# A change to a kernel

A Trainium2 kernel in Tile. Each change is traced through the code before it is run; then its result is given, and at the end why.

## The inputs

From the reference program:

~~~python
D_MODEL = 1024
BATCH = 1
SEQ = 512
DEPTH = 2
HEAD_DIM = 64
HA = 8
DIL_PATTERNS = ((128, 1), (512, 4), (2048, 16))
HB = 4
C_CONV = 512
CONV_K = 31
D_FF = 2816
N_BUCKETS = 32
REL_MAX_DIST = 2048
BLK = 128
MIX_W = 512
A_W = HA * HEAD_DIM
B_W = HB * 2 * HEAD_DIM
IN_W = 3 * A_W + 3 * B_W + 2 * C_CONV
N_BRANCH = 3
EPS = 1e-6
NEG = -1e30
kernel_name = "hybrid_gated_dilated_diff_conformer_block"
_drawn_inputs = setup_inputs
def setup_inputs(seed: int = 0) -> dict:
    key = jax.random.key(seed)
    ks = jax.random.split(key, 20)
    def nrm(k, shape, scale):
        return jax.random.normal(k, shape, jnp.float32) * scale
    D = D_MODEL
    return {
        "x": nrm(ks[0], (BATCH, SEQ, D), 1.0),
        "c": nrm(ks[1], (BATCH, D), 1.0),
        "rel_bias": nrm(ks[2], (N_BUCKETS, HA + HB), 0.2),
        "w_ada": nrm(ks[3], (DEPTH, D, 9 * D), 0.5 * D ** -0.5),
        "b_ada": nrm(ks[4], (DEPTH, 9 * D), 0.02),
        "norm_g": 1.0 + nrm(ks[5], (DEPTH, 3, D), 0.02),
        "w_ffn_in": nrm(ks[6], (DEPTH, 2, D, 2 * D_FF), D ** -0.5),
        "w_ffn_out": nrm(ks[7], (DEPTH, 2, D_FF, D), D_FF ** -0.5),
        "w_in": nrm(ks[8], (DEPTH, D, IN_W), D ** -0.5),
        "qk_gain": 1.0 + nrm(ks[9], (DEPTH, 6, HEAD_DIM), 0.02),
        "lambda_vec": nrm(ks[10], (DEPTH, 4, HEAD_DIM), 0.1),
        "subln_g": 1.0 + nrm(ks[11], (DEPTH, 2 * HEAD_DIM), 0.02),
        "conv_w": nrm(ks[12], (DEPTH, CONV_K, C_CONV), CONV_K ** -0.5),
        "conv_b": nrm(ks[13], (DEPTH, C_CONV), 0.02),
        "conv_ln_g": 1.0 + nrm(ks[14], (DEPTH, C_CONV), 0.02),
        "conv_ln_b": nrm(ks[15], (DEPTH, C_CONV), 0.02),
        "w_branch": nrm(ks[16], (DEPTH, N_BRANCH, MIX_W, D), MIX_W ** -0.5),
        "w_gate": nrm(ks[17], (DEPTH, D, N_BRANCH * D), D ** -0.5),
        "b_gate": nrm(ks[18], (DEPTH, N_BRANCH * D), 0.02),
        "w_out": nrm(ks[19], (DEPTH, D, D), D ** -0.5),
    }
def setup_inputs(seed=0):
    import zlib
    import numpy as np
    out = dict(_drawn_inputs(seed))
    spreads = {}
    factors = {'rel_bias': 3.77,
     'norm_g': 7.26,
     'qk_gain': 8.0,
     'lambda_vec': 8.0,
     'subln_g': 35.401,
     'conv_b': 22.649,
     'conv_ln_g': 42.166,
     'conv_ln_b': 42.043,
     'b_gate': 8.0}
    for name, (base, spread) in spreads.items():
        noise = np.random.default_rng([zlib.crc32(name.encode()), seed]).standard_normal(out[name].shape)
        drawn = base * np.exp(spread * noise) if base else spread * noise
        out[name] = __import__('jax').numpy.asarray(drawn.astype(out[name].dtype))
    for name, factor in factors.items():
        out[name] = (out[name] * factor).astype(out[name].dtype)
    return out
~~~

## The kernel

This version passes the check below.

~~~python
import math
from collections import deque
from contextlib import ExitStack
import numpy as np
import concourse.bacc as _bacc
import concourse.bass as bass
import concourse.tile as tile
from concourse import mybir
from concourse.bass_utils import run_bass_kernel_spmd
from concourse.masks import make_identity
F32 = mybir.dt.float32
F32R = mybir.dt.float32r
I32 = mybir.dt.int32
AF = mybir.ActivationFunctionType
ALU = mybir.AluOpType
AX = mybir.AxisListType
P = 128
T = 512
D = 1024
KD = 8
L = 2
FT = 22
GROUPS = ((0, 8), (8, 15), (15, 22))
HA = 8
HB = 4
NH = HA + HB
TAPS = 31
EPS = 1e-6
NEG = -1e30
HALF = (slice(0, 256), slice(256, 512))
FULL = slice(0, 512)
PO_BADA = 0
PO_NORM = 72
PO_BGATE = 96
PO_CONVW = 120
PO_CONVB = 244
PO_LNG = 248
PO_LNB = 252
PO_QA = 256
PO_KA = 257
PO_QB = 258
PO_KB = 259
PO_SUB = 260
NPAR = 261
PITCH = 768
def t5_bucket(dist):
    d = np.maximum(dist.astype(np.float32), np.float32(1.0))
    large = 16 + (np.log(d / np.float32(16)) / np.float32(math.log(2048 / 16))
                  * np.float32(16)).astype(np.int32)
    return np.where(dist < 16, dist, np.minimum(large, 31))
def distance_tables():
    d = 511 - np.arange(640)
    oh = np.zeros((32, 640), np.float32)
    ok = d >= 0
    oh[t5_bucket(np.maximum(d, 0))[ok], np.nonzero(ok)[0]] = 1.0
    count = np.where(ok, (d <= 128).astype(int) + (d % 4 == 0) + (d % 16 == 0), 0)
    add = np.zeros((NH, 640), np.float32)
    add[:HA] = np.where(count > 0, np.log(np.maximum(count, 1)), NEG).astype(np.float32)
    add[HA:] = np.where(ok, 0.0, NEG).astype(np.float32)
    return oh, add
class Trunk:
    def __init__(self, tc, ctx, io):
        self.tc = tc
        self.nc = tc.nc
        self.io = io
        E = ctx.enter_context
        self.cp = E(tc.tile_pool(name="const", bufs=1))
        self.wp = E(tc.tile_pool(name="weights", bufs=1))
        self.ap_ = E(tc.tile_pool(name="acts", bufs=1))
        self.pp = E(tc.tile_pool(name="psum", bufs=1, space=bass.MemoryType.PSUM))
        self.uid = 0
    def name(self, s):
        self.uid += 1
        return f"{s}_{self.uid}"
    def t2k(self, s="t"):
        return self.ap_.tile([P, T], F32, tag="t2k", name=self.name(s), bufs=5)
    def t4k(self, shape, dt, s="t"):
        return self.ap_.tile(shape, dt, tag="t4k", name=self.name(s), bufs=10)
    def small(self, n, s="sm", dt=F32):
        return self.ap_.tile([P, n], dt, tag=f"small{n}", name=self.name(s), bufs=5)
    def act_pair(self, s):
        return (self.ap_.tile([P, T], F32R, tag="ah", name=self.name(s + "h"), bufs=12),
                self.ap_.tile([P, T], F32R, tag="al", name=self.name(s + "l"), bufs=12))
    def bank(self, tag):
        return self.pp.tile([P, T], F32, tag=tag, name=self.name(tag),
                            bufs={"mm": 4, "s": 2, "t": 1, "o": 1}[tag])
    def wunit(self, src, n):
        nc = self.nc
        raw = self.wp.tile([P, 1024], F32, tag="wraw", name=self.name("wr"), bufs=3)
        hi = self.wp.tile([P, 1024], F32R, tag="whi", name=self.name("wh"), bufs=3)
        lo = self.wp.tile([P, 1024], F32R, tag="wlo", name=self.name("wl"), bufs=3)
        r = raw[:, :n]
        if len(src.shape) == 3:
            r = r.rearrange("p (a b) -> p a b", b=src.shape[2])
        nc.sync.dma_start(r, src)
        nc.scalar.activation(hi[:, :n], raw[:, :n], AF.Copy)
        nc.vector.tensor_tensor(lo[:, :n], raw[:, :n], hi[:, :n].bitcast(F32), op=ALU.subtract)
        return hi, lo
    def split(self, dst, src):
        hi, lo = dst
        self.nc.scalar.activation(hi, src, AF.Copy)
        self.nc.vector.tensor_tensor(lo, src, hi.bitcast(F32), op=ALU.subtract)
    def mm(self, ps, w, wcol, a, start, stop, rng=FULL):
        nc = self.nc
        ah, al = a
        nc.tensor.matmul(ps[:, rng], w[0][:, wcol], ah[:, rng], start=start, stop=False)
        nc.tensor.matmul(ps[:, rng], w[1][:, wcol], ah[:, rng], start=False, stop=False)
        nc.tensor.matmul(ps[:, rng], w[0][:, wcol], al[:, rng], start=False, stop=stop)
    def mmk(self, ps, w, acts, ks, first, last, rng=FULL, base=0):
        for k in ks:
            self.mm(ps, w, slice((k - base) * P, (k - base + 1) * P), acts[k],
                    k == first, k == last, rng)
    def rsqrt(self, v, n):
        nc = self.nc
        y = self.small(n, "rs")
        nh = self.small(n, "nh")
        t = self.small(n, "rt")
        nc.vector.tensor_scalar(y.bitcast(I32), v.bitcast(I32), 1, None, op0=ALU.logical_shift_right)
        nc.vector.tensor_scalar(y.bitcast(I32), y.bitcast(I32), -1.0, float(0x5F3759DF),
                                op0=ALU.mult, op1=ALU.add)
        nc.vector.tensor_scalar(nh, v, -0.5, None, op0=ALU.mult)
        for _ in range(3):
            nc.vector.tensor_tensor(t, y, y, op=ALU.mult)
            nc.vector.tensor_tensor(t, t, nh, op=ALU.mult)
            nc.vector.scalar_tensor_tensor(y, t, 1.5, y, op0=ALU.add, op1=ALU.mult)
        return y
    def token_sum(self, tiles, toks, scale, eps):
        nc = self.nc
        po = self.bank("o")
        n = len(toks)
        for c, t in enumerate(toks):
            for j, a in enumerate(tiles):
                nc.tensor.matmul(po[:, c:c + 1], a[:, t * P:(t + 1) * P], self.ones[:, 0:1],
                                 start=j == 0, stop=j == len(tiles) - 1)
        v = self.small(n, "ts")
        nc.vector.tensor_scalar(v, po[:, 0:n], scale, eps, op0=ALU.mult, op1=ALU.add)
        return v
    def token_bcast(self, col, toks):
        pb = self.bank("t")
        for c, t in enumerate(toks):
            self.nc.tensor.matmul(pb[:, t * P:(t + 1) * P], col[:, c:c + 1].to_broadcast([P, P]),
                                  self.ident, start=True, stop=True)
        return pb
    def setup(self):
        nc, io, cp = self.nc, self.io, self.cp
        self.x = [cp.tile([P, T], F32, name=f"x{k}") for k in range(KD)]
        for k in range(KD):
            nc.sync.dma_start(self.x[k], io["x"][:, k, :])
        self.h = [(cp.tile([P, T], F32R, name=f"hh{k}"), cp.tile([P, T], F32R, name=f"hl{k}"))
                  for k in range(KD)]
        self.acc = cp.tile([P, T], F32, name="ssq")
        self.ident = cp.tile([P, P], F32, name="ident")
        make_identity(nc, self.ident)
        self.ones = cp.tile([P, 2], F32, name="ones")
        nc.vector.memset(self.ones, 1.0)
        self.par = cp.tile([P, L, NPAR], F32, name="par")
        nc.sync.dma_start(self.par, io["par"])
        self.mod = [cp.tile([P, 72], F32, name=f"mod{l}") for l in range(L)]
        self.shift = [cp.tile([P, 24], F32, name=f"shift{l}") for l in range(L)]
        self.amp = [cp.tile([P, 24], F32, name=f"amp{l}") for l in range(L)]
        self.res = [cp.tile([P, 24], F32, name=f"res{l}") for l in range(L)]
    def p(self, l, o, n=1):
        return self.par[:, l, o:o + n]
    def tables(self):
        nc, io, cp = self.nc, self.io, self.cp
        oh = self.t4k([P, 1024], F32, "oh")
        nc.sync.dma_start(oh[:32, 0:640], io["onehot"])
        nc.sync.dma_start(oh[:32, 640:640 + NH], io["rel_bias"])
        rv = self.t4k([P, 1024], F32, "rv")
        nc.sync.dma_start(rv[:NH, 0:640], io["addtab"])
        for a, n in ((0, 512), (512, 128)):
            ps = self.bank("mm")
            nc.tensor.matmul(ps[:NH, 0:n], oh[:32, 640:640 + NH], oh[:32, a:a + n],
                             start=True, stop=True)
            nc.vector.tensor_tensor(rv[:NH, a:a + n], rv[:NH, a:a + n], ps[:NH, 0:n], op=ALU.add)
        nc.sync.dma_start(io["rvec"], rv[:NH, 0:640])
        for h in range(NH):
            b = io["bias"][h, :, 0:640]
            nc.sync.dma_start(bass.AP(tensor=b.tensor, offset=b.offset, ap=[[PITCH + 1, P], [1, 640]]),
                              io["rvec"][h:h + 1, :].to_broadcast([P, 640]))
        lv = self.t4k([P, 1024], F32, "lv")
        nc.sync.dma_start(lv[:, 0:512], bass.AP(tensor=io["lambda_vec"].tensor, offset=0,
                                                ap=[[0, P], [1, 512]]))
        s = self.small(4, "ls")
        for l in range(L):
            for j in range(2):
                a = l * 256 + j * 128
                nc.vector.scalar_tensor_tensor(lv[:, 512 + a:512 + a + 64], lv[:, a:a + 64], 1.0,
                                               lv[:, a + 64:a + 128], op0=ALU.mult, op1=ALU.mult,
                                               accum_out=s[:, 2 * l + j:2 * l + j + 1])
        e = self.small(4, "le")
        nc.scalar.activation(e, s, AF.Exp)
        self.neglam = cp.tile([P, L], F32, name="neglam")
        self.gcol = cp.tile([P, L, 3], F32, name="gcol")
        for l in range(L):
            lam_init = 0.8 - 0.6 * math.exp(-0.3 * l)
            nc.vector.tensor_tensor(self.neglam[:, l:l + 1], e[:, 2 * l + 1:2 * l + 2],
                                    e[:, 2 * l:2 * l + 1], op=ALU.subtract)
            nc.vector.tensor_scalar(self.neglam[:, l:l + 1], self.neglam[:, l:l + 1], -lam_init,
                                    None, op0=ALU.add)
            nc.vector.tensor_scalar(self.gcol[:, l, 0:1], self.p(l, PO_QA), 0.125, None, op0=ALU.mult)
            nc.vector.tensor_scalar(self.gcol[:, l, 1:2], self.p(l, PO_QB), 0.125, None, op0=ALU.mult)
            nc.vector.tensor_scalar(self.gcol[:, l, 2:3], self.p(l, PO_SUB), 1.0 - lam_init, None,
                                    op0=ALU.mult)
    def cond(self):
        nc = self.nc
        cb = self.t4k([P, D], F32, "cb")
        nc.sync.dma_start(cb, bass.AP(tensor=self.io["c"].tensor, offset=0, ap=[[0, P], [1, D]]))
        nc.scalar.activation(cb, cb, AF.Silu)
        return cb
    def ada(self, cb, l, e):
        nc = self.nc
        w = self.t4k([P, D], F32, "ada")
        nc.sync.dma_start(w, self.io["w_ada"][l, e])
        nc.vector.scalar_tensor_tensor(w, w, 1.0, cb, op0=ALU.mult, op1=ALU.mult,
                                       accum_out=self.mod[l][:, e:e + 1])
    def ada_done(self, l, s, kind, ks=(0, KD)):
        nc = self.nc
        a, b = ks
        m0 = (3 * s + kind) * 8
        m = self.mod[l][:, m0 + a:m0 + b]
        o = slice(8 * s + a, 8 * s + b)
        bias = self.p(l, PO_BADA + m0 + a, b - a)
        if kind == 0:
            nc.vector.tensor_tensor(self.shift[l][:, o], m, bias, op=ALU.add)
        elif kind == 1:
            nc.vector.tensor_tensor(m, m, bias, op=ALU.add)
            nc.vector.scalar_tensor_tensor(self.amp[l][:, o], m, 1.0,
                                           self.p(l, PO_NORM + 8 * s + a, b - a),
                                           op0=ALU.add, op1=ALU.mult)
        else:
            nc.vector.tensor_tensor(self.res[l][:, o], m, bias, op=ALU.add)
            if s != 1:
                nc.vector.tensor_scalar(self.res[l][:, o], self.res[l][:, o], 0.5, None, op0=ALU.mult)
    def ada_jobs(self, l, kinds):
        jobs = []
        for s, kind in kinds:
            for k in range(KD):
                jobs.append(lambda cb, s=s, kind=kind, k=k: self.ada(cb, l, (3 * s + kind) * 8 + k))
            last = jobs.pop()
            jobs.append(lambda cb, last=last, s=s, kind=kind: (last(cb), self.ada_done(l, s, kind)))
        return deque(jobs)
    def ssq(self, k, rng):
        nc = self.nc
        if k == 0:
            nc.scalar.activation(self.acc[:, rng], self.x[k][:, rng], AF.Square)
            return
        sq = self.t2k("sq")
        nc.scalar.activation(sq[:, rng], self.x[k][:, rng], AF.Square)
        nc.vector.tensor_tensor(self.acc[:, rng], self.acc[:, rng], sq[:, rng], op=ALU.add)
    def norm_rstd(self, toks):
        v = self.token_sum([self.acc], toks, 1.0 / D, EPS)
        return self.token_bcast(self.rsqrt(v, len(toks)), toks)
    def norm_h(self, l, s, k, pb, rng):
        nc = self.nc
        hx = self.t2k("hx")
        a = self.amp[l][:, 8 * s + k:8 * s + k + 1]
        b = self.shift[l][:, 8 * s + k:8 * s + k + 1]
        hi, lo = self.h[k]
        nc.vector.scalar_tensor_tensor(hx[:, rng], self.x[k][:, rng], a, pb[:, rng],
                                       op0=ALU.mult, op1=ALU.mult)
        nc.scalar.activation(hi[:, rng], hx[:, rng], AF.Identity, bias=b)
        nc.vector.scalar_tensor_tensor(lo[:, rng], hx[:, rng], b, hi[:, rng].bitcast(F32),
                                       op0=ALU.add, op1=ALU.subtract)
    def norm_half(self, l, s, hf):
        pb = self.norm_rstd((2 * hf, 2 * hf + 1))
        for k in range(KD):
            self.norm_h(l, s, k, pb, HALF[hf])
    def residual(self, l, s, d, ps, rng, stats):
        self.nc.vector.scalar_tensor_tensor(self.x[d][:, rng], ps[:, rng],
                                            self.res[l][:, 8 * s + d:8 * s + d + 1],
                                            self.x[d][:, rng], op0=ALU.mult, op1=ALU.add)
        if stats == "norm":
            self.ssq(d, rng)
        elif stats == "out":
            self.nc.sync.dma_start(self.io["out"][:, d, rng], self.x[d][:, rng])
    def tail(self, l, s, unit, acts, ks, base, stats, nxt):
        a, b = ks
        late = b - 1
        w0, w1 = unit(0), unit(1)
        p0, p1 = self.bank("mm"), self.bank("mm")
        self.mmk(p0, w0, acts, range(a, late), a, late, base=base)
        self.mmk(p1, w1, acts, range(a, late), a, late, base=base)
        self.mmk(p0, w0, acts, (late,), a, late, base=base)
        self.residual(l, s, 0, p0, FULL, stats)
        self.mmk(p1, w1, acts, (late,), a, late, base=base)
        self.residual(l, s, 1, p1, FULL, stats)
        whole = KD - 2 if stats else KD
        for d in range(2, whole):
            w = unit(d)
            ps = self.bank("mm")
            self.mmk(ps, w, acts, range(a, b), a, late, base=base)
            self.residual(l, s, d, ps, FULL, stats)
        if whole < KD:
            ws = [unit(d) for d in (6, 7)]
            pss = [self.bank("mm") for _ in ws]
            for hf in range(2):
                for i in range(2):
                    self.mmk(pss[i], ws[i], acts, range(a, b), a, late, HALF[hf], base=base)
                    self.residual(l, s, 6 + i, pss[i], HALF[hf], stats)
                if nxt:
                    nxt(hf)
    def ffn(self, l, f, ada, stats, nxt, first=None):
        nc, io = self.nc, self.io
        s = 2 * f
        cb = self.cond() if ada else None
        acts = {}
        start = 0
        def finish(m, pg, pu):
            sl = self.t2k("sil")
            nc.scalar.activation(sl, pg, AF.Silu)
            nc.vector.tensor_tensor(sl, sl, pu, op=ALU.mult)
            acts[m] = self.act_pair("a")
            self.split(acts[m], sl)
        def unit(g):
            a, b = GROUPS[g]
            return lambda d: self.wunit(io[f"w_down{g}"][l, f, d], (b - a) * P)
        if first:
            start = 3
            banks = [self.bank(t) for t in ("mm", "mm", "mm", "mm", "s", "s")]
            for k in range(KD):
                w = first(k, cb)
                for j in range(6):
                    self.mm(banks[j], w, slice(j * P, (j + 1) * P), self.h[k], k == 0, k == KD - 1)
            for m in range(3):
                finish(m, banks[2 * m], banks[2 * m + 1])
        pend = None
        for m in range(start, FT):
            gw = self.wunit(io["w_ffn_in"][l, f, m, 0], 1024)
            uw = self.wunit(io["w_ffn_in"][l, f, m, 1], 1024)
            pg, pu = self.bank("mm"), self.bank("mm")
            for hf in (HALF if m == 0 else (FULL,)):
                self.mmk(pg, gw, self.h, range(KD), 0, KD - 1, hf)
                self.mmk(pu, uw, self.h, range(KD), 0, KD - 1, hf)
            finish(m, pg, pu)
            for _ in range(4):
                if ada:
                    ada.popleft()(cb)
            if pend is not None:
                g = pend
                for d in range(KD):
                    w = unit(g)(d)
                    ps = self.bank("mm")
                    a, b = GROUPS[g]
                    self.mmk(ps, w, acts, range(a, b), a, b - 1, base=a)
                    self.residual(l, s, d, ps, FULL, None)
                pend = None
            for g in range(2):
                if m == GROUPS[g][1] - 1:
                    pend = g
        self.tail(l, s, unit(2), acts, GROUPS[2], GROUPS[2][0], stats, nxt)
    def conv_in(self, l):
        nc, io = self.nc, self.io
        self.up = []
        for j in range(4):
            w1 = self.wunit(io["w_u"][l, j], 1024)
            w2 = self.wunit(io["w_u"][l, 4 + j], 1024)
            p1, p2 = self.bank("mm"), self.bank("mm")
            for hf in (HALF if j == 0 else (FULL,)):
                self.mmk(p2, w2, self.h, range(KD), 0, KD - 1, hf)
                self.mmk(p1, w1, self.h, range(KD), 0, KD - 1, hf)
            u = self.ap_.tile([P, T + TAPS - 1], F32, tag="z", name=self.name("u"), bufs=8)
            nc.gpsimd.memset(u[:, 0:TAPS - 1], 0.0)
            sg = self.t2k("sg")
            nc.scalar.activation(sg, p2, AF.Sigmoid)
            nc.vector.tensor_tensor(u[:, TAPS - 1:], sg, p1, op=ALU.mult)
            self.up.append(u)
    def ztile(self, s):
        t = self.ap_.tile([P, T + TAPS - 1], F32, tag="z", name=self.name(s), bufs=8)
        return t[:, 0:T]
    def conv_jobs(self, l):
        nc = self.nc
        self.ca = [self.ztile("ca") for _ in range(4)]
        jobs = []
        def tap(j, i):
            w = self.p(l, PO_CONVW + j * TAPS + i)
            if i == 0:
                nc.vector.tensor_scalar(self.ca[j], self.up[j][:, 0:T], w, self.p(l, PO_CONVB + j),
                                        op0=ALU.mult, op1=ALU.add)
            else:
                nc.vector.scalar_tensor_tensor(self.ca[j], self.up[j][:, i:i + T], w, self.ca[j],
                                               op0=ALU.mult, op1=ALU.add)
        for j in range(4):
            for i in range(TAPS):
                jobs.append(lambda j=j, i=i: tap(j, i))
        return deque(jobs)
    def conv_out(self, l):
        nc = self.nc
        ca = self.ca
        toks = range(4)
        mean = self.token_sum(ca, toks, 1.0 / 512, 0.0)
        pb = self.token_bcast(mean, toks)
        sqs = []
        for j in range(4):
            nc.vector.tensor_tensor(ca[j], ca[j], pb, op=ALU.subtract)
            sq = self.t2k("sq")
            nc.scalar.activation(sq, ca[j], AF.Square)
            sqs.append(sq)
        v = self.token_sum(sqs, toks, 1.0 / 512, EPS)
        pb = self.token_bcast(self.rsqrt(v, 4), toks)
        y = []
        for j in range(4):
            g, b = self.p(l, PO_LNG + j), self.p(l, PO_LNB + j)
            nc.vector.tensor_tensor(ca[j], ca[j], pb, op=ALU.mult)
            sg = self.t2k("sg")
            nc.scalar.activation(sg, ca[j], AF.Sigmoid, bias=b, scale=g)
            nc.vector.tensor_scalar(ca[j], ca[j], g, b, op0=ALU.mult, op1=ALU.add)
            nc.vector.tensor_tensor(ca[j], ca[j], sg, op=ALU.mult)
            a = self.act_pair("yc")
            self.split(a, ca[j])
            y.append(a)
        return y
    def project(self, l, i, st):
        nc, io = self.nc, self.io
        st["ps"] = ps = [self.bank("mm") for _ in range(4)]
        for sub in range(4):
            w = self.wunit(io["w_qkv"][l, i, :, sub * 768:(sub + 1) * 768], 768)
            for t in range(4):
                for kk in range(2):
                    k = sub * 2 + kk
                    hs = slice(t * P, (t + 1) * P)
                    ws = slice(kk * 384, (kk + 1) * 384)
                    hi, lo = self.h[k]
                    o = ps[t][:, 0:384]
                    nc.tensor.matmul(o, hi[:, hs], w[0][:, ws], start=k == 0, stop=False)
                    nc.tensor.matmul(o, hi[:, hs], w[1][:, ws], start=False, stop=False)
                    nc.tensor.matmul(o, lo[:, hs], w[0][:, ws], start=False, stop=k == KD - 1)
                yield
    def qkv_evac(self, l, i, st):
        nc, io = self.nc, self.io
        qk = self.t4k([P, 4, 256], F32, "qk")
        v = self.t4k([P, 2, 4, P], F32R, "v")
        ss = self.small(16, "ss")
        for t in range(4):
            ps = st["ps"][t]
            sq = self.t2k("sq")
            nc.scalar.activation(sq[:, 0:256], ps[:, 0:256], AF.Square)
            nc.vector.tensor_reduce(ss[:, 4 * t:4 * t + 4],
                                    sq[:, 0:256].rearrange("p (a b) -> p a b", b=64),
                                    axis=AX.X, op=ALU.add)
            nc.vector.tensor_copy(qk[:, t, :], ps[:, 0:256])
            nc.scalar.activation(v[:, 0, t, :], ps[:, 256:384], AF.Copy)
            nc.vector.tensor_tensor(v[:, 1, t, :], ps[:, 256:384], v[:, 0, t, :].bitcast(F32),
                                    op=ALU.subtract)
        nc.vector.tensor_scalar(ss, ss, 1.0 / 64, EPS, op0=ALU.mult, op1=ALU.add)
        r = self.rsqrt(ss, 16)
        q4 = qk.rearrange("p t (a b) -> p (t a) b", b=64)
        nc.vector.tensor_tensor(q4, q4, r.rearrange("p (a b) -> p a b", b=1).to_broadcast([P, 16, 64]),
                                op=ALU.mult)
        st["qk"], st["v"] = qk, v
        n = 2 if i < 4 else 1
        h0 = 2 * i if i < 4 else HA + i - 4
        st["G"] = g = self.t4k([P, 2, T], F32, "G")
        for j in range(n):
            nc.sync.dma_start(g[:, j, :], io["bias"][h0 + j, :, P - 1:P - 1 + T])
    def qk_transpose(self, l, i, st, which):
        nc = self.nc
        if which == 0:
            g = self.gcol[:, l, 0:1] if i < 4 else self.gcol[:, l, 1:2]
        else:
            g = self.p(l, PO_KA if i < 4 else PO_KB)
        pt = self.bank("t")
        for t in range(4):
            nc.tensor.transpose(pt[:, t * P:(t + 1) * P], st["qk"][:, t, which * P:(which + 1) * P],
                                self.ident)
        r = self.t4k([P, 2, T], F32R, "qT")
        nc.scalar.activation(r[:, 0, :], pt, AF.Copy, scale=g)
        nc.vector.scalar_tensor_tensor(r[:, 1, :], pt, g, r[:, 0, :].bitcast(F32),
                                       op0=ALU.mult, op1=ALU.subtract)
        st["qT" if which == 0 else "kT"] = r
    def scores(self, st, part, gi, n, den):
        nc = self.nc
        w = (n + 1) * P
        qs = slice(n * P, (n + 1) * P)
        r = slice(part * 64, part * 64 + 64)
        q, k = st["qT"], st["kT"]
        ps = self.bank("s")
        for x, (a, b) in enumerate(((0, 0), (0, 1), (1, 0))):
            nc.tensor.matmul(ps[:, 0:w], q[r, a, qs], k[r, b, 0:w], start=x == 0, stop=x == 2)
        e = self.t2k("p")
        m = self.small(1, "m")
        nc.vector.tensor_tensor_reduce(e[:, 0:w], ps[:, 0:w], st["G"][:, gi, T - w:T], scale=-1.0,
                                       scalar=3e38, op0=ALU.add, op1=ALU.min, accum_out=m)
        nc.scalar.activation(e[:, 0:w], e[:, 0:w], AF.Exp, bias=m, scale=-1.0, accum_out=den)
        return e
    def attn_jobs(self, l, i, st, ys):
        nc = self.nc
        A = i < 4
        steps = [(hh, n) for n in range(4) for hh in range(2)] if A else [(0, n) for n in range(4)]
        den = self.small(8, "den")
        dat = {}
        def sa(j):
            hh, n = steps[j]
            if A:
                dat[j] = self.scores(st, hh, hh, n, den[:, 2 * n + hh:2 * n + hh + 1])
                return
            w = (n + 1) * P
            e0 = self.scores(st, 0, 0, n, den[:, 2 * n:2 * n + 1])
            e1 = self.scores(st, 1, 0, n, den[:, 2 * n + 1:2 * n + 2])
            rd = self.small(2, "rd")
            nc.vector.reciprocal(rd, den[:, 2 * n:2 * n + 2])
            nc.vector.tensor_tensor(rd[:, 1:2], rd[:, 1:2], self.neglam[:, l:l + 1], op=ALU.mult)
            nc.vector.tensor_scalar(e1[:, 0:w], e1[:, 0:w], rd[:, 1:2], None, op0=ALU.mult)
            nc.vector.scalar_tensor_tensor(e0[:, 0:w], e0[:, 0:w], rd[:, 0:1], e1[:, 0:w],
                                           op0=ALU.mult, op1=ALU.add)
            dat[j] = e0
        def sb(j):
            hh, n = steps[j]
            w = (n + 1) * P
            pt = self.bank("t")
            for kb in range(n + 1):
                nc.tensor.transpose(pt[:, kb * P:(kb + 1) * P], dat[j][:, kb * P:(kb + 1) * P], self.ident)
            r = self.t4k([P, 2, T], F32R, "pT")
            self.split((r[:, 0, 0:w], r[:, 1, 0:w]), pt[:, 0:w])
            dat[j] = r
        def sc(j):
            hh, n = steps[j]
            if "o" not in st:
                st["o"] = self.bank("o")
            cols = slice(hh * 64, hh * 64 + 64) if A else slice(0, P)
            o = st["o"][:, n * P + cols.start:n * P + cols.stop]
            v = st["v"]
            for kb in range(n + 1):
                ks = slice(kb * P, (kb + 1) * P)
                for x, (a, b) in enumerate(((0, 0), (0, 1), (1, 0))):
                    nc.tensor.matmul(o, dat[j][:, a, ks], v[:, b, kb, cols],
                                     start=kb == 0 and x == 0, stop=kb == n and x == 2)
        def fin():
            o = st["o"]
            y = self.t2k("y")
            st["y"] = y
            if A:
                rd = self.small(8, "rd")
                nc.vector.reciprocal(rd, den)
                nc.vector.tensor_tensor(y.rearrange("p (a b) -> p a b", b=64),
                                        o.rearrange("p (a b) -> p a b", b=64),
                                        rd.rearrange("p (a b) -> p a b", b=1).to_broadcast([P, 8, 64]),
                                        op=ALU.mult)
            else:
                ss = self.small(4, "ss")
                for n in range(4):
                    sl = slice(n * P, (n + 1) * P)
                    nc.scalar.activation(y[:, sl], o[:, sl], AF.Square, accum_out=ss[:, n:n + 1])
                nc.vector.tensor_scalar(ss, ss, 1.0 / P, EPS, op0=ALU.mult, op1=ALU.add)
                r = self.rsqrt(ss, 4)
                nc.vector.tensor_tensor(y.rearrange("p (a b) -> p a b", b=P),
                                        o.rearrange("p (a b) -> p a b", b=P),
                                        r.rearrange("p (a b) -> p a b", b=1).to_broadcast([P, 4, P]),
                                        op=ALU.mult)
        def fin2():
            y = st["y"]
            pt = self.bank("t")
            for t in range(4):
                nc.tensor.transpose(pt[:, t * P:(t + 1) * P], y[:, t * P:(t + 1) * P], self.ident)
            a = self.act_pair("y")
            if A:
                self.split(a, pt)
            else:
                g = self.gcol[:, l, 2:3]
                nc.scalar.activation(a[0], pt, AF.Copy, scale=g)
                nc.vector.scalar_tensor_tensor(a[1], pt, g, a[0].bitcast(F32),
                                               op0=ALU.mult, op1=ALU.subtract)
            ys.append(a)
        jobs = [lambda: self.qk_transpose(l, i, st, 0), lambda: self.qk_transpose(l, i, st, 1)]
        ns = len(steps)
        def slot(j):
            if j < ns:
                sa(j)
            if 0 <= j - 1 < ns:
                sb(j - 1)
            if 0 <= j - 2 < ns:
                sc(j - 2)
        for j in range(ns + 2):
            jobs.append(lambda j=j: slot(j))
        jobs.append(fin)
        jobs.append(fin2)
        return jobs
    def mixer(self, l, stats, nxt):
        nc, io = self.nc, self.io
        self.conv_in(l)
        conv = self.conv_jobs(l)
        queue = deque()
        ya, yb = [], []
        for i in range(8):
            st = {}
            for b, _ in enumerate(self.project(l, i, st)):
                if b >= 2 and queue:
                    queue.popleft()()
                if conv:
                    conv.popleft()()
            while queue:
                queue.popleft()()
            self.qkv_evac(l, i, st)
            queue.extend(self.attn_jobs(l, i, st, ya if i < 4 else yb))
        while conv:
            conv.popleft()()
        z = [None] * KD
        def gate(br, d, y, bw, c):
            gw = self.wunit(io["w_gate"][l, br * 8 + d], 1024)
            pg = self.bank("mm")
            self.mmk(pg, gw, self.h, range(KD), 0, KD - 1)
            pb = self.bank("mm")
            for k in range(4):
                self.mm(pb, bw, slice(c + k * P, c + (k + 1) * P), y[k], k == 0, k == 3)
            sg = self.t2k("sg") if br else self.ztile("z")
            nc.scalar.activation(sg, pg, AF.Sigmoid, bias=self.p(l, PO_BGATE + br * 8 + d))
            nc.vector.tensor_tensor(sg, sg, pb, op=ALU.mult)
            if br == 0:
                z[d] = sg
            else:
                nc.vector.tensor_tensor(z[d], z[d], sg, op=ALU.add)
        zs = {}
        for br in range(3):
            if br == 2:
                while queue:
                    queue.popleft()()
            if br == 0:
                yc = self.conv_out(l)
            y = (yc, ya, yb)[br]
            wbr = (2, 0, 1)[br]
            for d in range(KD):
                if d % 2 == 0:
                    bw = self.wunit(io["w_branch"][l, wbr, d // 2], 1024)
                gw = self.wunit(io["w_gate"][l, wbr * 8 + d], 1024)
                pg = self.bank("mm")
                self.mmk(pg, gw, self.h, range(KD), 0, KD - 1)
                pb = self.bank("mm")
                c = (d % 2) * 512
                for k in range(4):
                    self.mm(pb, bw, slice(c + k * P, c + (k + 1) * P), y[k], k == 0, k == 3)
                sg = self.t2k("sg") if br else self.ztile("z")
                nc.scalar.activation(sg, pg, AF.Sigmoid, bias=self.p(l, PO_BGATE + wbr * 8 + d))
                nc.vector.tensor_tensor(sg, sg, pb, op=ALU.mult)
                if br == 0:
                    z[d] = sg
                else:
                    nc.vector.tensor_tensor(z[d], z[d], sg, op=ALU.add)
                if br == 2:
                    zs[d] = self.act_pair("z")
                    self.split(zs[d], z[d])
                for _ in range(2):
                    if queue:
                        queue.popleft()()
        self.tail(l, 1, lambda d: self.wunit(io["w_out"][l, d], 1024), zs, (0, KD), 0, stats, nxt)
    def run(self, stop=6):
        nc, io = self.nc, self.io
        self.setup()
        cb = self.cond()
        for k in range(KD):
            self.ssq(k, FULL)
        pb = self.norm_rstd(range(4))
        def first(k, _):
            self.ada(cb, 0, k)
            self.ada(cb, 0, 8 + k)
            self.ada_done(0, 0, 0, (k, k + 1))
            self.ada_done(0, 0, 1, (k, k + 1))
            self.norm_h(0, 0, k, pb, FULL)
            return self.wunit(io["w_ffn_in"][0, 0, 0:3, :, :, k * P:(k + 1) * P]
                              .rearrange("m g p c -> p (m g) c"), 768)
        ada0 = self.ada_jobs(0, [(0, 2), (1, 0), (1, 1), (1, 2), (2, 0), (2, 1), (2, 2)])
        ada1 = self.ada_jobs(1, [(s, k) for s in range(3) for k in range(3)])
        n = 0
        for l in range(L):
            for s in range(3):
                n += 1
                end = n == stop
                stats = "out" if end else "norm"
                if end:
                    nxt = None
                else:
                    nl, ns = (l, s + 1) if s < 2 else (l + 1, 0)
                    nxt = lambda hf, nl=nl, ns=ns: self.norm_half(nl, ns, hf)
                if s == 1:
                    self.mixer(l, stats, nxt)
                else:
                    self.ffn(l, s // 2, ada0 if n == 1 else ada1 if n == 3 else None, stats, nxt,
                             first if n == 1 else None)
                    if n == 1:
                        self.tables()
                if end:
                    return
def _col(v):
    return v.reshape(-1, P).T
def _layouts(x, c, rel_bias, w_ada, b_ada, norm_g, w_ffn_in, w_ffn_out, w_in, qk_gain,
             lambda_vec, subln_g, conv_w, conv_b, conv_ln_g, conv_ln_b, w_branch, w_gate,
             b_gate, w_out):
    A = np.ascontiguousarray
    f = {}
    f["x"] = A(x[0].T.reshape(KD, P, T).transpose(1, 0, 2))
    f["c"] = A(c)
    f["rel_bias"] = A(rel_bias)
    f["w_ada"] = A(w_ada.transpose(0, 2, 1).reshape(L, 72, P, D))
    f["w_ffn_in"] = A(w_ffn_in.reshape(L, 2, KD, P, 2, FT, P).transpose(0, 1, 5, 4, 3, 2, 6)
                      .reshape(L, 2, FT, 2, P, KD * P))
    wo = w_ffn_out.reshape(L, 2, FT, P, KD, P).transpose(0, 1, 4, 3, 2, 5)
    for g, (a, b) in enumerate(GROUPS):
        f[f"w_down{g}"] = A(wo[:, :, :, :, a:b].reshape(L, 2, KD, P, (b - a) * P))
    w4 = w_in.reshape(L, KD, P, -1)
    qkv = w4[..., :3072].reshape(L, KD, P, 2, 3, 4, P).transpose(0, 3, 5, 2, 1, 4, 6)
    f["w_qkv"] = A(qkv.reshape(L, 8, P, KD * 384))
    f["w_u"] = A(w4[..., 3072:].reshape(L, KD, P, 8, P).transpose(0, 3, 2, 1, 4).reshape(L, 8, P, D))
    f["w_gate"] = A(w_gate.reshape(L, KD, P, 24, P).transpose(0, 3, 2, 1, 4).reshape(L, 24, P, D))
    f["w_branch"] = A(w_branch.reshape(L, 3, 4, P, 4, 2, P).transpose(0, 1, 4, 3, 5, 2, 6)
                      .reshape(L, 3, 4, P, D))
    f["w_out"] = A(w_out.reshape(L, KD, P, KD, P).transpose(0, 3, 2, 1, 4).reshape(L, KD, P, D))
    f["lambda_vec"] = A(lambda_vec)
    par = np.zeros((P, L, NPAR), np.float32)
    for l in range(L):
        q = par[:, l]
        q[:, PO_BADA:PO_BADA + 72] = _col(b_ada[l])
        q[:, PO_NORM:PO_NORM + 24] = _col(norm_g[l])
        q[:, PO_BGATE:PO_BGATE + 24] = _col(b_gate[l])
        q[:, PO_CONVW:PO_CONVW + 124] = conv_w[l].reshape(TAPS, 4, P).transpose(2, 1, 0).reshape(P, 124)
        q[:, PO_CONVB:PO_CONVB + 4] = _col(conv_b[l])
        q[:, PO_LNG:PO_LNG + 4] = _col(conv_ln_g[l])
        q[:, PO_LNB:PO_LNB + 4] = _col(conv_ln_b[l])
        q[:, PO_QA] = np.tile(qk_gain[l, 0], 2)
        q[:, PO_KA] = np.tile(qk_gain[l, 1], 2)
        q[:, PO_QB] = qk_gain[l, 2:4].reshape(-1)
        q[:, PO_KB] = qk_gain[l, 4:6].reshape(-1)
        q[:, PO_SUB] = subln_g[l]
    f["par"] = par
    f["onehot"], f["addtab"] = distance_tables()
    return f
def program(arrays, stop=6):
    nc = _bacc.Bacc("TRN2", target_bir_lowering=False, num_devices=1)
    io = {n: nc.dram_tensor(f"in_{n}", a.shape, F32, kind="ExternalInput").ap()
          for n, a in arrays.items()}
    io["out"] = nc.dram_tensor("out_x", [P, KD, T], F32, kind="ExternalOutput").ap()
    with tile.TileContext(nc) as tc, ExitStack() as ctx:
        dp = ctx.enter_context(tc.tile_pool(name="scratch", bufs=1, space=bass.MemoryType.DRAM))
        io["rvec"] = dp.tile([NH, 640], F32, name="rvec")
        io["bias"] = dp.tile([NH, P, PITCH], F32, name="bias")
        Trunk(tc, ctx, io).run(stop)
    return nc
def kernel(**inputs):
    arrays = _layouts(**{n: np.asarray(a) for n, a in inputs.items()})
    nc = program(arrays)
    got = run_bass_kernel_spmd(nc, [{f"in_{n}": a for n, a in arrays.items()}], core_ids=[0])
    o = got.results[0]["out_x"]
    return np.ascontiguousarray(o.transpose(1, 0, 2).reshape(D, T).T)[None]
~~~

## The check

Each version is built for the chip and then run in the instruction-level simulator with its race detector on. The run must end, and the outputs must be finite and agree with the reference within bounds. A version can fail by a data race, a semaphore race, a deadlock, NaN or inf, wrong values, a read of memory that it has not written, or a refusal by the build. The simulator fills memory that was never written with NaN and refuses most reads of bytes that still belong to an earlier tile. Tile gives a tile its slot at its first write; tiles of one tag take their slots in the order in which the code first writes them, while other ready work may be reordered; a deadlock over slots is found when the kernel is built.

## Change 1, to the kernel above

~~~diff
--- before.py
+++ after.py
@@ -100,12 +100,18 @@
         hi, lo = dst
         self.nc.scalar.activation(hi, src, AF.Copy)
         self.nc.vector.tensor_tensor(lo, src, hi.bitcast(F32), op=ALU.subtract)
-    def mm(self, ps, w, wcol, a, start, stop, rng=FULL):
+    def mm_steps(self, ps, w, wcol, a, start, stop, rng=FULL):
         nc = self.nc
         ah, al = a
         nc.tensor.matmul(ps[:, rng], w[0][:, wcol], ah[:, rng], start=start, stop=False)
+        yield
         nc.tensor.matmul(ps[:, rng], w[1][:, wcol], ah[:, rng], start=False, stop=False)
+        yield
         nc.tensor.matmul(ps[:, rng], w[0][:, wcol], al[:, rng], start=False, stop=stop)
+        yield
+    def mm(self, *args):
+        for _ in self.mm_steps(*args):
+            pass
     def mmk(self, ps, w, acts, ks, first, last, rng=FULL, base=0):
         for k in ks:
             self.mm(ps, w, slice((k - base) * P, (k - base + 1) * P), acts[k],
@@ -412,7 +418,7 @@
         return y
     def project(self, l, i, st):
         nc, io = self.nc, self.io
-        st["ps"] = ps = [self.bank("mm") for _ in range(4)]
+        ps = [self.bank("mm") for _ in range(4)]
         for sub in range(4):
             w = self.wunit(io["w_qkv"][l, i, :, sub * 768:(sub + 1) * 768], 768)
             for t in range(4):
@@ -423,25 +429,30 @@
                     hi, lo = self.h[k]
                     o = ps[t][:, 0:384]
                     nc.tensor.matmul(o, hi[:, hs], w[0][:, ws], start=k == 0, stop=False)
+                    yield
                     nc.tensor.matmul(o, hi[:, hs], w[1][:, ws], start=False, stop=False)
+                    yield
                     nc.tensor.matmul(o, lo[:, hs], w[0][:, ws], start=False, stop=k == KD - 1)
-                yield
-    def qkv_evac(self, l, i, st):
+                    if k < KD - 1 or t < 3:
+                        yield
+        self.qkv_evac(l, i, st, ps)
+        yield
+    def qkv_evac(self, l, i, st, pss):
         nc, io = self.nc, self.io
         qk = self.t4k([P, 4, 256], F32, "qk")
         v = self.t4k([P, 2, 4, P], F32R, "v")
         ss = self.small(16, "ss")
         for t in range(4):
-            ps = st["ps"][t]
+            ps = pss[t]
             sq = self.t2k("sq")
             nc.scalar.activation(sq[:, 0:256], ps[:, 0:256], AF.Square)
-            nc.vector.tensor_reduce(ss[:, 4 * t:4 * t + 4],
-                                    sq[:, 0:256].rearrange("p (a b) -> p a b", b=64),
-                                    axis=AX.X, op=ALU.add)
             nc.vector.tensor_copy(qk[:, t, :], ps[:, 0:256])
             nc.scalar.activation(v[:, 0, t, :], ps[:, 256:384], AF.Copy)
             nc.vector.tensor_tensor(v[:, 1, t, :], ps[:, 256:384], v[:, 0, t, :].bitcast(F32),
                                     op=ALU.subtract)
+            nc.vector.tensor_reduce(ss[:, 4 * t:4 * t + 4],
+                                    sq[:, 0:256].rearrange("p (a b) -> p a b", b=64),
+                                    axis=AX.X, op=ALU.add)
         nc.vector.tensor_scalar(ss, ss, 1.0 / 64, EPS, op0=ALU.mult, op1=ALU.add)
         r = self.rsqrt(ss, 16)
         q4 = qk.rearrange("p t (a b) -> p (t a) b", b=64)
@@ -468,63 +479,68 @@
         nc.vector.scalar_tensor_tensor(r[:, 1, :], pt, g, r[:, 0, :].bitcast(F32),
                                        op0=ALU.mult, op1=ALU.subtract)
         st["qT" if which == 0 else "kT"] = r
-    def scores(self, st, part, gi, n, den):
+    def scores(self, st, parts, gis, n, dens, pull):
         nc = self.nc
         w = (n + 1) * P
         qs = slice(n * P, (n + 1) * P)
-        r = slice(part * 64, part * 64 + 64)
         q, k = st["qT"], st["kT"]
-        ps = self.bank("s")
+        pss = [self.bank("s") for _ in parts]
         for x, (a, b) in enumerate(((0, 0), (0, 1), (1, 0))):
-            nc.tensor.matmul(ps[:, 0:w], q[r, a, qs], k[r, b, 0:w], start=x == 0, stop=x == 2)
-        e = self.t2k("p")
-        m = self.small(1, "m")
-        nc.vector.tensor_tensor_reduce(e[:, 0:w], ps[:, 0:w], st["G"][:, gi, T - w:T], scale=-1.0,
-                                       scalar=3e38, op0=ALU.add, op1=ALU.min, accum_out=m)
-        nc.scalar.activation(e[:, 0:w], e[:, 0:w], AF.Exp, bias=m, scale=-1.0, accum_out=den)
-        return e
-    def attn_jobs(self, l, i, st, ys):
+            for part, ps in zip(parts, pss):
+                r = slice(part * 64, part * 64 + 64)
+                nc.tensor.matmul(ps[:, 0:w], q[r, a, qs], k[r, b, 0:w], start=x == 0, stop=x == 2)
+            if x < 2 and w < 384:
+                pull(1)
+        es = []
+        for ps, gi, den in zip(pss, gis, dens):
+            e = self.t2k("p")
+            m = self.small(1, "m")
+            nc.vector.tensor_tensor_reduce(e[:, 0:w], ps[:, 0:w], st["G"][:, gi, T - w:T], scale=-1.0,
+                                           scalar=3e38, op0=ALU.add, op1=ALU.min, accum_out=m)
+            nc.scalar.activation(e[:, 0:w], e[:, 0:w], AF.Exp, bias=m, scale=-1.0, accum_out=den)
+            es.append(e)
+        return es
+    def attention(self, l, i, st, ys, pull):
         nc = self.nc
         A = i < 4
         steps = [(hh, n) for n in range(4) for hh in range(2)] if A else [(0, n) for n in range(4)]
         den = self.small(8, "den")
         dat = {}
-        def sa(j):
-            hh, n = steps[j]
+        def sa(n):
+            w = (n + 1) * P
+            e0, e1 = self.scores(st, (0, 1), (0, 1) if A else (0, 0), n,
+                                 (den[:, 2 * n:2 * n + 1], den[:, 2 * n + 1:2 * n + 2]), pull)
             if A:
-                dat[j] = self.scores(st, hh, hh, n, den[:, 2 * n + hh:2 * n + hh + 1])
+                dat[n] = [e0, e1]
                 return
-            w = (n + 1) * P
-            e0 = self.scores(st, 0, 0, n, den[:, 2 * n:2 * n + 1])
-            e1 = self.scores(st, 1, 0, n, den[:, 2 * n + 1:2 * n + 2])
             rd = self.small(2, "rd")
             nc.vector.reciprocal(rd, den[:, 2 * n:2 * n + 2])
             nc.vector.tensor_tensor(rd[:, 1:2], rd[:, 1:2], self.neglam[:, l:l + 1], op=ALU.mult)
             nc.vector.tensor_scalar(e1[:, 0:w], e1[:, 0:w], rd[:, 1:2], None, op0=ALU.mult)
             nc.vector.scalar_tensor_tensor(e0[:, 0:w], e0[:, 0:w], rd[:, 0:1], e1[:, 0:w],
                                            op0=ALU.mult, op1=ALU.add)
-            dat[j] = e0
-        def sb(j):
-            hh, n = steps[j]
+            dat[n] = [e0]
+        def sb(n, x):
             w = (n + 1) * P
             pt = self.bank("t")
             for kb in range(n + 1):
-                nc.tensor.transpose(pt[:, kb * P:(kb + 1) * P], dat[j][:, kb * P:(kb + 1) * P], self.ident)
+                ks = slice(kb * P, (kb + 1) * P)
+                nc.tensor.transpose(pt[:, ks], dat[n][x][:, ks], self.ident)
             r = self.t4k([P, 2, T], F32R, "pT")
             self.split((r[:, 0, 0:w], r[:, 1, 0:w]), pt[:, 0:w])
-            dat[j] = r
-        def sc(j):
-            hh, n = steps[j]
+            dat[n][x] = r
+        def sc(n, j):
             if "o" not in st:
                 st["o"] = self.bank("o")
-            cols = slice(hh * 64, hh * 64 + 64) if A else slice(0, P)
-            o = st["o"][:, n * P + cols.start:n * P + cols.stop]
             v = st["v"]
+            m = P // len(dat[n])
             for kb in range(n + 1):
                 ks = slice(kb * P, (kb + 1) * P)
                 for x, (a, b) in enumerate(((0, 0), (0, 1), (1, 0))):
-                    nc.tensor.matmul(o, dat[j][:, a, ks], v[:, b, kb, cols],
+                    nc.tensor.matmul(st["o"][:, n * P + j * m:n * P + j * m + m], dat[n][j][:, a, ks],
+                                     v[:, b, kb, j * m:j * m + m],
                                      start=kb == 0 and x == 0, stop=kb == n and x == 2)
+                    pull(1)
         def fin():
             o = st["o"]
             y = self.t2k("y")
@@ -561,86 +577,87 @@
                 nc.vector.scalar_tensor_tensor(a[1], pt, g, a[0].bitcast(F32),
                                                op0=ALU.mult, op1=ALU.subtract)
             ys.append(a)
-        jobs = [lambda: self.qk_transpose(l, i, st, 0), lambda: self.qk_transpose(l, i, st, 1)]
-        ns = len(steps)
-        def slot(j):
-            if j < ns:
-                sa(j)
-            if 0 <= j - 1 < ns:
-                sb(j - 1)
-            if 0 <= j - 2 < ns:
-                sc(j - 2)
-        for j in range(ns + 2):
-            jobs.append(lambda j=j: slot(j))
-        jobs.append(fin)
-        jobs.append(fin2)
-        return jobs
+        base = pull.count
+        def pull_to(n):
+            pull(max(0, base + n - pull.count))
+        self.qk_transpose(l, i, st, 0)
+        pull_to(6)
+        self.qk_transpose(l, i, st, 1)
+        pull_to(14)
+        for n, upto in enumerate((20, 30, 42, 56, 74, 94)):
+            if n < 4:
+                sa(n)
+            for j in range(2 if A else 1):
+                if 0 <= n - 2 < 4:
+                    sc(n - 2, j)
+                if 0 <= n - 1 < 4:
+                    left = base + upto - pull.count
+                    pull(max(0, left // (3 - j)))
+                    sb(n - 1, j)
+            pull_to(upto)
+        fin()
+        return fin2
+    def gate(self, l, wbr, d, y, bw, c, z, first):
+        nc, io = self.nc, self.io
+        gw = self.wunit(io["w_gate"][l, wbr * 8 + d], 1024)
+        pg = self.bank("mm")
+        for k in range(KD):
+            yield from self.mm_steps(pg, gw, slice(k * P, (k + 1) * P), self.h[k], k == 0, k == KD - 1)
+        pb = self.bank("mm")
+        for k in range(4):
+            yield from self.mm_steps(pb, bw, slice(c + k * P, c + (k + 1) * P), y[k], k == 0, k == 3)
+        sg = self.ztile("z") if first else self.t2k("sg")
+        nc.scalar.activation(sg, pg, AF.Sigmoid, bias=self.p(l, PO_BGATE + wbr * 8 + d))
+        nc.vector.tensor_tensor(sg, sg, pb, op=ALU.mult)
+        if first:
+            z[d] = sg
+        else:
+            nc.vector.tensor_tensor(z[d], z[d], sg, op=ALU.add)
+    def gates(self, l, wbr, y, z, first):
+        for d in range(KD):
+            if d % 2 == 0:
+                bw = self.wunit(self.io["w_branch"][l, wbr, d // 2], 1024)
+            yield from self.gate(l, wbr, d, y, bw, (d % 2) * 512, z, first)
     def mixer(self, l, stats, nxt):
         nc, io = self.nc, self.io
         self.conv_in(l)
         conv = self.conv_jobs(l)
-        queue = deque()
-        ya, yb = [], []
-        for i in range(8):
-            st = {}
-            for b, _ in enumerate(self.project(l, i, st)):
-                if b >= 2 and queue:
-                    queue.popleft()()
-                if conv:
+        ya, yb, z = [], [], [None] * KD
+        sts = [{} for _ in range(8)]
+        def stream():
+            for i in range(1, 8):
+                yield from self.project(l, i, sts[i])
+            yield from self.gates(l, 0, ya, z, True)
+        filler = stream()
+        def pull(n):
+            for _ in range(n):
+                next(filler, None)
+                pull.count += 1
+                if pull.count % 5 == 0 and conv:
                     conv.popleft()()
-            while queue:
-                queue.popleft()()
-            self.qkv_evac(l, i, st)
-            queue.extend(self.attn_jobs(l, i, st, ya if i < 4 else yb))
+        pull.count = 0
+        with self.tc.manual_schedule(engines={mybir.EngineType.PE}):
+            for _ in self.project(l, 0, sts[0]):
+                pass
+            pull(40)
+            late = None
+            for i in range(8):
+                late = self.attention(l, i, sts[i], ya if i < 4 else yb, pull)
+                pull(6)
+                late()
         while conv:
             conv.popleft()()
-        z = [None] * KD
-        def gate(br, d, y, bw, c):
-            gw = self.wunit(io["w_gate"][l, br * 8 + d], 1024)
-            pg = self.bank("mm")
-            self.mmk(pg, gw, self.h, range(KD), 0, KD - 1)
-            pb = self.bank("mm")
-            for k in range(4):
-                self.mm(pb, bw, slice(c + k * P, c + (k + 1) * P), y[k], k == 0, k == 3)
-            sg = self.t2k("sg") if br else self.ztile("z")
-            nc.scalar.activation(sg, pg, AF.Sigmoid, bias=self.p(l, PO_BGATE + br * 8 + d))
-            nc.vector.tensor_tensor(sg, sg, pb, op=ALU.mult)
-            if br == 0:
-                z[d] = sg
-            else:
-                nc.vector.tensor_tensor(z[d], z[d], sg, op=ALU.add)
+        yc = self.conv_out(l)
+        for _ in filler:
+            pass
+        for _ in self.gates(l, 1, yb, z, False):
+            pass
+        for _ in self.gates(l, 2, yc, z, False):
+            pass
         zs = {}
-        for br in range(3):
-            if br == 2:
-                while queue:
-                    queue.popleft()()
-            if br == 0:
-                yc = self.conv_out(l)
-            y = (yc, ya, yb)[br]
-            wbr = (2, 0, 1)[br]
-            for d in range(KD):
-                if d % 2 == 0:
-                    bw = self.wunit(io["w_branch"][l, wbr, d // 2], 1024)
-                gw = self.wunit(io["w_gate"][l, wbr * 8 + d], 1024)
-                pg = self.bank("mm")
-                self.mmk(pg, gw, self.h, range(KD), 0, KD - 1)
-                pb = self.bank("mm")
-                c = (d % 2) * 512
-                for k in range(4):
-                    self.mm(pb, bw, slice(c + k * P, c + (k + 1) * P), y[k], k == 0, k == 3)
-                sg = self.t2k("sg") if br else self.ztile("z")
-                nc.scalar.activation(sg, pg, AF.Sigmoid, bias=self.p(l, PO_BGATE + wbr * 8 + d))
-                nc.vector.tensor_tensor(sg, sg, pb, op=ALU.mult)
-                if br == 0:
-                    z[d] = sg
-                else:
-                    nc.vector.tensor_tensor(z[d], z[d], sg, op=ALU.add)
-                if br == 2:
-                    zs[d] = self.act_pair("z")
-                    self.split(zs[d], z[d])
-                for _ in range(2):
-                    if queue:
-                        queue.popleft()()
+        for d in range(KD):
+            zs[d] = self.act_pair("z")
+            self.split(zs[d], z[d])
         self.tail(l, 1, lambda d: self.wunit(io["w_out"][l, d], 1024), zs, (0, KD), 0, stats, nxt)
     def run(self, stop=6):
         nc, io = self.nc, self.io
~~~

### Trace

1. Hunks in order.
   - `mm` becomes the generator `mm_steps` plus a draining wrapper.
   - `project` yields after each matmul and calls `qkv_evac` itself (tags mm, t4k, t2k, small16).
   - `qkv_evac` takes `pss` and its reduce moves down.
   - `scores` handles two parts in two "s" banks.
   - `attn_jobs` becomes `attention`, with `pull` calls inside.
   - `gate`/`gates` are generators (mm, whi/wlo/wraw, z or t2k).
   - `mixer` pulls from one filler under `manual_schedule` for PE. `conv_out` and the z splits move.

2. `mm(self, *args)`: does any caller use keywords? `mmk` passes `rng` by position, and `first` passes six positionals. The triple of matmuls is unchanged, so this closes.

3. Steps per projection: 4 sub × 4 t × 2 kk × 3 = 96 matmuls. The very last, k=7 and t=3, skips its yield (`if k < KD - 1 or t < 3`), and the evac is followed by one. That gives 96 nexts, with the evac inside the 96th.

4. Pulls per A head, as offsets.
   - Transposes reach 6, then 14. n=0: scores pull 2, then up to 20. n=1: 22, 24, 27, 30.
   - n=2: 33, 36, 39, 40, then 42. n=3: 48, 50, 56.
   - n=4: sc(2,0) to 65, 3 more to 68, sc(2,1) to 77, past 74; `max(0, ...)` holds.
   - n=5: 24 pulls to 101, past 94. `pull(6)` ends at 107.
   - A B head uses half the sc pulls and ends at 100.
   - Heads therefore start at 40, 147, 254, 361, 468, 568, 668, 768, and the last ends at 868.

5. Is `sts[i]` filled before head i reads `st["qk"]`? Evac i runs at 96·i: 96, 192, 288, 384, 480, 576, 672. Each precedes the start of head i (147, 254, ..., 768), and falls after the start of head i−1. So all keys exist, and lookahead is one head. `ya` has four entries at 468, while gates start at 673, so `y[k]` is valid.

6. t4k, 10 slots. Head 2 meets its evac at offset 34, in n=2 before sb(1,0): v, G, qT, kT live (4), pT of n=0 part 1 (1), plus qk, v, G of the next head: 8. sb(1,0) makes 9; sc(0,1) frees one and sb(1,1) restores 9. After sa(3) in n=3, G, qT and kT have no later reader. Head 3 (offset 23) also peaks at 9. Head 6 (offset 4, between the transposes): qk, v, G, qT plus 3, then kT, is 8. Every count fits.

7. t2k, 5 slots. Head 2's evac meets e0,e1 of n=1 and of n=2 (4) plus one sq: 5. The next sq needs the previous one's reduce, which is traced before it. `y` lives only across `pull(6)`, where first gates use z, not t2k. small16: ss, y, nh, t is 4 of 5. small8: den, rd.

8. PSUM banks. A paused projection holds 4 mm banks; attention uses only s, t, o, so nothing in it asks for mm. scores takes 2 "s" banks, both released by `tensor_tensor_reduce`. The two parts are different row tiles (partitions 0-63 and 64-127) writing different banks; the Trainium skill's PSUM page forbids different row tiles in one bank at the same time, and here they are separate tiles. The "o" groups: sc(n,0) finishes its `stop` before sc(n,1) starts, so a bit clear over the bank hits only completed columns. Intervening filler matmuls go to mm.

9. Weights, 3 slots: projection w is one; gates hold bw and gw, two. While the filler is paused over `conv_out`, nothing else asks for a unit.

10. z, 8 slots. up takes 4 and ca 4. Conv pops one tap every 5 pulls: 124 taps finish by pull 620, before gates at 673, so up is released. ca stays live until `conv_out`, which is now traced after the attention loop. How many z tiles are written before it? Each gate has 36 yields, so z[d] is written on gates-next 36(d+1)+1: 37, 73, 109, 145, 181. By pull 868 there have been 196 nexts. So z[0] to z[4] are traced first: 4 ca + 5 z = 9, over 8. In strict program order z[4] has no slot.

11. Is that a cycle? z[4]'s first write is the ScalarE sigmoid; the fixed order covers only PE.
    - PE work in the block after it: gate 5's first 16 matmuls, plus the rest of head 7. mm holds pg4, pb4 (kept by the blocked sigmoid and multiply) and pg5: 3 of 4. gw5 needs the third weight slot at most, beside bw4 and gw4. So the PE block drains without z[4].
    - `conv_out` needs "o" (free after head 7's `fin`), "t" (free after `fin2`), four sq and one sg in t2k, small4, and act pairs: ya 4 + yb 4 + yc 4 = 12 of 12. None has tag z, none reads z[4], and in each of those tags its tiles come before the later gates' tiles.
    - Its final `split(a, ca[j])` releases ca[j], after which z[4] gets a slot. z[5..7] follow, needing three more of the four ca slots.
    
    Only tiles of one tag are held to written order, and other ready work may pass, so this is a stall rather than a cycle.

12. Remaining places. `conv_out` runs after `while conv` empties the queue, so ca is complete. pg5 stays partly accumulated in its own mm bank while `conv_out` writes o and t; the filler then resumes with start=False. Branch order is now 0, 1, 2 with y = ya, yb, yc, matching `w_branch` and `w_gate` indices; the sum order shifts only rounding. zs splits follow all z adds; act pairs of ya, yb, yc have no later reader then, so 8 of 12 fit. The moved reduce still reads sq after its Square.

13. `manual_schedule` is not printed; its keyword and exact behaviour are taken as used.

14. Weighing: data flow, counts and banks close. The riskiest new access is z[4]'s write at pull 853 with eight z slots taken; it is closed by `self.split(a, ca[j])` in `conv_out`, which can be reached without it. A slot deadlock is the only serious alternative, should the builder refuse to pass the blocked write. The forecast is a pass.

Verdict before the run: it passes the check (chance of passing: 70 in 100).

### Result

The version passed the check.

## Why change 1 passed

A near version deadlocked:

~~~text
DeadlockException: Deadlock detected!
Tile pT_861_5051 (needed by I-5052, InstActivation from kernel.py::101) is waiting for a slot of tag 't4k' of pool 'acts' (bufs=10); all of that tag's slots are held by G_732_4385, G_801_4725, G_859_5046, qT_831_4903, qT_833_4919, qk_791_4681, qk_849_5002, v_723_4342, v_792_4682, v_850_5003.
Tile wh_903_5290 (needed by I-5293, InstActivation from kernel.py::96) is waiting for a slot of tag 'whi' of pool 'weights' (bufs=3); all of that tag's slots are held by wh_868_5061, wh_883_5140, wh_896_5221.
[cut]
~~~

From that version to this one (the hunks that bear on the fault; 4 others are left out):

~~~diff
--- before.py
+++ after.py
@@ -501,12 +507,11 @@
         den = self.small(8, "den")
         dat = {}
-        def sa(j):
-            hh, n = steps[j]
+        def sa(n):
+            w = (n + 1) * P
+            e0, e1 = self.scores(st, (0, 1), (0, 1) if A else (0, 0), n,
+                                 (den[:, 2 * n:2 * n + 1], den[:, 2 * n + 1:2 * n + 2]), pull)
             if A:
-                dat[j], = self.scores(st, (hh,), (hh,), n, (den[:, 2 * n + hh:2 * n + hh + 1],), pull)
+                dat[n] = [e0, e1]
                 return
-            w = (n + 1) * P
-            e0, e1 = self.scores(st, (0, 1), (0, 0), n,
-                                 (den[:, 2 * n:2 * n + 1], den[:, 2 * n + 1:2 * n + 2]), pull)
             rd = self.small(2, "rd")
             nc.vector.reciprocal(rd, den[:, 2 * n:2 * n + 2])
@@ -574,21 +578,22 @@
                                                op0=ALU.mult, op1=ALU.subtract)
             ys.append(a)
+        base = pull.count
+        def pull_to(n):
+            pull(max(0, base + n - pull.count))
         self.qk_transpose(l, i, st, 0)
-        pull(6)
+        pull_to(6)
         self.qk_transpose(l, i, st, 1)
-        pull(8)
-        ns = len(steps)
-        for j in range(ns + 2):
-            if j < ns:
-                sa(j)
-            pull(4 if A else 8)
-            if 0 <= j - 2 < ns:
-                sc(j - 2)
-            elif A:
-                pull(3)
-            else:
-                pull(6)
-            if 0 <= j - 1 < ns:
-                sb(j - 1)
+        pull_to(14)
+        for n, upto in enumerate((20, 30, 42, 56, 74, 94)):
+            if n < 4:
+                sa(n)
+            for j in range(2 if A else 1):
+                if 0 <= n - 2 < 4:
+                    sc(n - 2, j)
+                if 0 <= n - 1 < 4:
+                    left = base + upto - pull.count
+                    pull(max(0, left // (3 - j)))
+                    sb(n - 1, j)
+            pull_to(upto)
         fin()
         return fin2
@@ -627,11 +630,11 @@
             yield from self.gates(l, 0, ya, z, True)
         filler = stream()
-        count = [0]
         def pull(n):
             for _ in range(n):
                 next(filler, None)
-                count[0] += 1
-                if count[0] % 5 == 0 and conv:
+                pull.count += 1
+                if pull.count % 5 == 0 and conv:
                     conv.popleft()()
+        pull.count = 0
         with self.tc.manual_schedule(engines={mybir.EngineType.PE}):
             for _ in self.project(l, 0, sts[0]):
~~~

The place where the near version broke is tag `t4k`, with 10 slots, because the filler runs `qkv_evac` for later heads while a head is in progress. The deciding rule comes from the code: one projection is 96 nexts, so the pulls per head set how many heads' `qk`, `v` and `G` are live.

`pull_to` with `upto` keeps an A head at 107 pulls and a B head at 100. Heads start at 40, 147, 254, 361, 468, 568, 668 and 768, and the evacs fall at 96, 192, 288, 384, 480, 576 and 672. Each evac therefore falls one head ahead, and the peak is 9.

The near version's fixed pulls come to 128 per A head inside `attention`, by its printed lines with the `scores` and `sc` above; its pull after each head is not printed. With five or six there, head 3 starts near 440. The evac of head 5, at 480, falls on the last pull of head 3's first `sc`, since only one name, the transpose bank, lies between `G_859` and `pT_861`, while head 4's tiles from pull 384 are still unused. Head 3 holds `v`, `G`, `qT` and `kT` (named `qT` too), and heads 4 and 5 hold three each: ten.

The holder list matches: three `G`, three `v`, two `qk`, two `qT`. `pT_861_5051` gets no slot. Head 3's later scores, which would release `G` and both `qT`, stand behind it in the PE order. The `whi` wait is likely a consequence.

On a chip. No chip run of this version is shown, and a pass in the simulator leaves that open.

The trace in hindsight. The forecast was right. Steps 3 to 6 decided it: 96 nexts per projection, the pull offsets, one head of lookahead and a `t4k` peak of 9 all recount. Step 6 does not count heads 0, 1, 4 and 5 one by one; in traced order they recount to 6, 6, 8 and 8, since in heads 0 and 1 the evac (offsets 56 and 45) falls after `sa(3)`.

Step 14 ranks the z[4] write at pull 853 as riskiest; it is a real stall that clears, but the near version broke on `t4k`, which step 6 had closed. The result settles that the builder gets past the z[4] stall. Steps 11 and 13 rested on `manual_schedule`, whose code is not printed.

To carry over. When a generator feeds one phase's work into another by counted pulls, add up the pulls per consumer against the yields per producer over all trips: a surplus accumulates, and if it grows large enough over the trips, two later producers' tiles are live at once beside the consumer's and the tag's slots can run out.
